# Weight-chunk loading and its high/low float32r split moved from the Sync queue and VectorE to GpSimd DMAs with an accumulating DMA

A Trainium2 kernel in Tile, reviewed for correctness before it was run.

## The reference

~~~python
import math
import jax, jax.numpy as jnp
from jax import lax
import numpy as np
D_MODEL = 1024
BATCH = 1
SEQ = 512
DEPTH = 2
HEAD_DIM = 64
BLOCK = 128
LRU_WIDTH = D_MODEL // 2
LRU_BLOCKS = 8
LRU_BLOCK = LRU_WIDTH // LRU_BLOCKS
CONV_WIDTH = 4
LRU_C = 8.0
FOX_HEADS = (D_MODEL // 2) // HEAD_DIM
DIL_HEADS = (D_MODEL // 2) // HEAD_DIM
DIL_PATTERN = ((128, 1), (512, 4), (2048, 16))
SWA_Q_HEADS = (D_MODEL // 2) // HEAD_DIM
SWA_KV_HEADS = 2
SWA_WINDOW = 128
MEM_LEN = 256
XA_HEADS = 4
XA_HEAD_DIM = D_MODEL // XA_HEADS
D_FF = 4 * D_MODEL
ROPE_THETA = 10000.0
EPS = 1e-6
N_EVEN = (DEPTH + 1) // 2
N_ODD = DEPTH // 2
FOX_W = FOX_HEADS * HEAD_DIM
DIL_W = DIL_HEADS * HEAD_DIM
SWA_QW = SWA_Q_HEADS * HEAD_DIM
SWA_KW = SWA_KV_HEADS * HEAD_DIM
AB_IN = 2 * LRU_WIDTH + 3 * FOX_W + FOX_HEADS
AB_MIX = LRU_WIDTH + FOX_W
CD_IN = 3 * DIL_W + SWA_QW + 2 * SWA_KW
CD_MIX = DIL_W + SWA_QW
kernel_name = "hybrid_rglru_fox_dilated_swa_trunk"
def rmsnorm(x, g):
    xf = x.astype(jnp.float32)
    y = xf * lax.rsqrt(jnp.mean(xf * xf, axis=-1, keepdims=True) + EPS)
    return (y * g.astype(jnp.float32)).astype(x.dtype)
def rope(x, pos):
    half = x.shape[-1] // 2
    inv = ROPE_THETA ** (-jnp.arange(half, dtype=jnp.float32) / half)
    ang = pos.astype(jnp.float32)[:, None] * inv[None, :]
    cos = jnp.cos(ang)[None, :, None, :]
    sin = jnp.sin(ang)[None, :, None, :]
    xf = x.astype(jnp.float32)
    x1, x2 = xf[..., :half], xf[..., half:]
    return jnp.concatenate([x1 * cos - x2 * sin, x2 * cos + x1 * sin], axis=-1).astype(x.dtype)
def causal_depthwise_conv(u, w, b):
    out = lax.conv_general_dilated(
        u, w[:, None, :].astype(u.dtype), window_strides=(1,),
        padding=[(CONV_WIDTH - 1, 0)], dimension_numbers=("NWC", "WIO", "NWC"),
        feature_group_count=u.shape[-1])
    return out + b.astype(u.dtype)
def _linear_recurrence_combine(e1, e2):
    a1, b1 = e1
    a2, b2 = e2
    return a1 * a2, a2 * b1 + b2
def rg_lru(u, w_a, b_a, w_i, b_i, lam):
    bsz, s, c = u.shape
    uf = u.astype(jnp.float32)
    ub = uf.reshape(bsz, s, LRU_BLOCKS, LRU_BLOCK)
    r = jax.nn.sigmoid(jnp.einsum("bsgc,gcd->bsgd", ub, w_a.astype(jnp.float32)).reshape(bsz, s, c) + b_a.astype(jnp.float32))
    i = jax.nn.sigmoid(jnp.einsum("bsgc,gcd->bsgd", ub, w_i.astype(jnp.float32)).reshape(bsz, s, c) + b_i.astype(jnp.float32))
    log_a = -LRU_C * r * jax.nn.softplus(-lam.astype(jnp.float32))
    a = jnp.exp(log_a)
    x_in = jnp.sqrt(-jnp.expm1(2.0 * log_a)) * (i * uf)
    _, h = lax.associative_scan(_linear_recurrence_combine, (a, x_in), axis=1)
    return h.astype(u.dtype)
def forgetting_attention(q, k, v, log_f):
    s_len = q.shape[1]
    scale = q.shape[-1] ** -0.5
    c = jnp.cumsum(log_f, axis=1).transpose(0, 2, 1)
    outs = []
    for blk in range(s_len // BLOCK):
        q0, q1 = blk * BLOCK, (blk + 1) * BLOCK
        sc = jnp.einsum("bqhd,bkhd->bhqk", q[:, q0:q1], k[:, :q1]).astype(jnp.float32) * scale
        bias = c[:, :, q0:q1, None] - c[:, :, None, :q1]
        mask = jnp.arange(q0, q1)[:, None] >= jnp.arange(q1)[None, :]
        p = jax.nn.softmax(jnp.where(mask, sc + bias, -jnp.inf), axis=-1)
        outs.append(jnp.einsum("bhqk,bkhd->bqhd", p, v[:, :q1].astype(jnp.float32)))
    return jnp.concatenate(outs, axis=1).astype(q.dtype)
def banded_partial(q, k, v, max_dist):
    n, l, hk, g, dh = q.shape
    nb = -(-l // BLOCK)
    lp = nb * BLOCK
    pad = lp - l
    qb = jnp.pad(q, ((0, 0), (0, pad), (0, 0), (0, 0), (0, 0))).reshape(n, nb, BLOCK, hk, g, dh)
    kp = jnp.pad(k, ((0, 0), (BLOCK, pad), (0, 0), (0, 0))).reshape(n, nb + 1, BLOCK, hk, dh)
    vp = jnp.pad(v, ((0, 0), (BLOCK, pad), (0, 0), (0, 0))).reshape(n, nb + 1, BLOCK, hk, dh)
    kb = jnp.concatenate([kp[:, :-1], kp[:, 1:]], axis=2)
    vb = jnp.concatenate([vp[:, :-1], vp[:, 1:]], axis=2)
    sc = jnp.einsum("nbqhgd,nbkhd->nbhgqk", qb, kb).astype(jnp.float32) * dh ** -0.5
    qpos = jnp.arange(BLOCK)[:, None] + BLOCK
    kpos = jnp.arange(2 * BLOCK)[None, :]
    dist = qpos - kpos
    blk = jnp.arange(nb)[:, None, None]
    valid = (dist >= 0) & (dist <= max_dist) & (blk * BLOCK - BLOCK + kpos >= 0)
    sc = jnp.where(valid[None, :, None, None], sc, -jnp.inf)
    m = jnp.max(sc, axis=-1)
    p = jnp.exp(sc - m[..., None])
    den = jnp.sum(p, axis=-1)
    num = jnp.einsum("nbhgqk,nbkhd->nbqhgd", p, vb.astype(jnp.float32)).reshape(n, lp, hk, g, dh)[:, :l]
    m = m.transpose(0, 1, 4, 2, 3).reshape(n, lp, hk, g)[:, :l]
    den = den.transpose(0, 1, 4, 2, 3).reshape(n, lp, hk, g)[:, :l]
    return num, m, den
def dilated_attention(q, k, v):
    bsz, s, h, dh = q.shape
    nums, ms, dens = [], [], []
    for window, dil in DIL_PATTERN:
        l = s // dil
        def to_classes(t):
            return t.reshape(bsz, l, dil, h, dh).transpose(0, 2, 1, 3, 4).reshape(bsz * dil, l, h, dh)
        num, m, den = banded_partial(to_classes(q)[:, :, :, None, :], to_classes(k), to_classes(v), window // dil)
        nums.append(num[:, :, :, 0].reshape(bsz, dil, l, h, dh).transpose(0, 2, 1, 3, 4).reshape(bsz, s, h, dh))
        ms.append(m[..., 0].reshape(bsz, dil, l, h).transpose(0, 2, 1, 3).reshape(bsz, s, h))
        dens.append(den[..., 0].reshape(bsz, dil, l, h).transpose(0, 2, 1, 3).reshape(bsz, s, h))
    m_tot = ms[0]
    for m in ms[1:]:
        m_tot = jnp.maximum(m_tot, m)
    num_tot = sum(nm * jnp.exp(m - m_tot)[..., None] for nm, m in zip(nums, ms))
    den_tot = sum(dn * jnp.exp(m - m_tot) for dn, m in zip(dens, ms))
    return (num_tot / den_tot[..., None]).astype(q.dtype)
def sliding_window_sink_attention(q, k, v, sink):
    bsz, s, hq, dh = q.shape
    hk = k.shape[2]
    g = hq // hk
    num, m, den = banded_partial(q.reshape(bsz, s, hk, g, dh), k, v, SWA_WINDOW - 1)
    sink_g = sink.astype(jnp.float32).reshape(hk, g)
    m2 = jnp.maximum(m, sink_g)
    w = jnp.exp(m - m2)
    out = num * w[..., None] / (den * w + jnp.exp(sink_g - m2))[..., None]
    return out.reshape(bsz, s, hq, dh).astype(q.dtype)
def mixer_rglru_fox(h, w_in, conv_w, conv_b, w_a, b_a, w_i, b_i, lam, b_f, w_out):
    bsz, s, _ = h.shape
    z = h @ w_in
    u, gate, q, k, v, f_logit = jnp.split(
        z, [LRU_WIDTH, 2 * LRU_WIDTH, 2 * LRU_WIDTH + FOX_W, 2 * LRU_WIDTH + 2 * FOX_W, 2 * LRU_WIDTH + 3 * FOX_W], axis=-1)
    y_a = rg_lru(causal_depthwise_conv(u, conv_w, conv_b), w_a, b_a, w_i, b_i, lam) * jax.nn.gelu(gate)
    log_f = jax.nn.log_sigmoid(f_logit.astype(jnp.float32) + b_f.astype(jnp.float32))
    shp = (bsz, s, FOX_HEADS, HEAD_DIM)
    y_b = forgetting_attention(q.reshape(shp), k.reshape(shp), v.reshape(shp), log_f).reshape(bsz, s, FOX_W)
    return jnp.concatenate([y_a, y_b], axis=-1) @ w_out
def mixer_dilated_swa(h, w_in, sink, w_out):
    bsz, s, _ = h.shape
    pos = jnp.arange(s)
    z = h @ w_in
    qc, kc, vc, qd, kd, vd = jnp.split(
        z, [DIL_W, 2 * DIL_W, 3 * DIL_W, 3 * DIL_W + SWA_QW, 3 * DIL_W + SWA_QW + SWA_KW], axis=-1)
    dshp = (bsz, s, DIL_HEADS, HEAD_DIM)
    y_c = dilated_attention(rope(qc.reshape(dshp), pos), rope(kc.reshape(dshp), pos), vc.reshape(dshp))
    kshp = (bsz, s, SWA_KV_HEADS, HEAD_DIM)
    y_d = sliding_window_sink_attention(rope(qd.reshape(bsz, s, SWA_Q_HEADS, HEAD_DIM), pos),
                                        rope(kd.reshape(kshp), pos), vd.reshape(kshp), sink)
    return jnp.concatenate([y_c.reshape(bsz, s, DIL_W), y_d.reshape(bsz, s, SWA_QW)], axis=-1) @ w_out
def memory_cross_attention(h, mem, g_mem, w_q, w_kv, w_o):
    bsz, s, _ = h.shape
    mem_n = rmsnorm(mem, g_mem)
    q = (h @ w_q).reshape(bsz, s, XA_HEADS, XA_HEAD_DIM)
    k, v = jnp.split(mem_n @ w_kv, 2, axis=-1)
    k = k.reshape(bsz, -1, XA_HEADS, XA_HEAD_DIM)
    v = v.reshape(bsz, -1, XA_HEADS, XA_HEAD_DIM)
    sc = jnp.einsum("bqhd,bkhd->bhqk", q, k).astype(jnp.float32) * XA_HEAD_DIM ** -0.5
    p = jax.nn.softmax(sc, axis=-1)
    o = jnp.einsum("bhqk,bkhd->bqhd", p, v.astype(jnp.float32)).astype(h.dtype)
    return o.reshape(bsz, s, D_MODEL) @ w_o
def squared_relu_mlp(h, w_up, w_down):
    return jnp.square(jax.nn.relu(h @ w_up)) @ w_down
def setup_inputs(seed: int = 0) -> dict:
    key = jax.random.key(seed)
    ks = iter(jax.random.split(key, 40))
    f32 = jnp.float32
    def nrm(shape, scale):
        return scale * jax.random.normal(next(ks), shape, f32)
    def gain(shape):
        return 1.0 + 0.05 * jax.random.normal(next(ks), shape, f32)
    a8 = jax.random.uniform(next(ks), (N_EVEN, LRU_WIDTH), f32, 0.9, 0.999)
    a0 = a8 ** (1.0 / LRU_C)
    lru_lambda = jnp.log(a0) - jnp.log1p(-a0)
    return {
        "x": nrm((BATCH, SEQ, D_MODEL), 1.0),
        "mem": nrm((BATCH, MEM_LEN, D_MODEL), 1.0),
        "ab_norm": gain((N_EVEN, D_MODEL)),
        "ab_w_in": nrm((N_EVEN, D_MODEL, AB_IN), D_MODEL ** -0.5),
        "ab_conv_w": nrm((N_EVEN, CONV_WIDTH, LRU_WIDTH), CONV_WIDTH ** -0.5),
        "ab_conv_b": nrm((N_EVEN, LRU_WIDTH), 0.05),
        "lru_w_a": nrm((N_EVEN, LRU_BLOCKS, LRU_BLOCK, LRU_BLOCK), LRU_BLOCK ** -0.5),
        "lru_b_a": nrm((N_EVEN, LRU_WIDTH), 0.05),
        "lru_w_i": nrm((N_EVEN, LRU_BLOCKS, LRU_BLOCK, LRU_BLOCK), LRU_BLOCK ** -0.5),
        "lru_b_i": nrm((N_EVEN, LRU_WIDTH), 0.05),
        "lru_lambda": lru_lambda,
        "fox_b_f": jax.random.uniform(next(ks), (N_EVEN, FOX_HEADS), f32, 1.0, 4.0),
        "ab_w_out": nrm((N_EVEN, AB_MIX, D_MODEL), AB_MIX ** -0.5),
        "cd_norm": gain((N_ODD, D_MODEL)),
        "cd_w_in": nrm((N_ODD, D_MODEL, CD_IN), D_MODEL ** -0.5),
        "cd_sink": nrm((N_ODD, SWA_Q_HEADS), 0.5),
        "cd_w_out": nrm((N_ODD, CD_MIX, D_MODEL), CD_MIX ** -0.5),
        "xa_norm": gain((DEPTH, D_MODEL)),
        "xa_mem_norm": gain((DEPTH, D_MODEL)),
        "xa_w_q": nrm((DEPTH, D_MODEL, D_MODEL), D_MODEL ** -0.5),
        "xa_w_kv": nrm((DEPTH, D_MODEL, 2 * D_MODEL), D_MODEL ** -0.5),
        "xa_w_o": nrm((DEPTH, D_MODEL, D_MODEL), D_MODEL ** -0.5),
        "mlp_norm": gain((DEPTH, D_MODEL)),
        "mlp_w_up": nrm((DEPTH, D_MODEL, D_FF), D_MODEL ** -0.5),
        "mlp_w_down": nrm((DEPTH, D_FF, D_MODEL), D_FF ** -0.5),
        "final_norm": gain((D_MODEL,)),
    }
def reference(x, mem, ab_norm, ab_w_in, ab_conv_w, ab_conv_b, lru_w_a, lru_b_a, lru_w_i, lru_b_i,
              lru_lambda, fox_b_f, ab_w_out, cd_norm, cd_w_in, cd_sink, cd_w_out,
              xa_norm, xa_mem_norm, xa_w_q, xa_w_kv, xa_w_o, mlp_norm, mlp_w_up, mlp_w_down, final_norm):
    h = x
    for layer in range(DEPTH):
        j = layer // 2
        if layer % 2 == 0:
            h = h + mixer_rglru_fox(rmsnorm(h, ab_norm[j]), ab_w_in[j], ab_conv_w[j], ab_conv_b[j],
                                    lru_w_a[j], lru_b_a[j], lru_w_i[j], lru_b_i[j], lru_lambda[j],
                                    fox_b_f[j], ab_w_out[j])
        else:
            h = h + mixer_dilated_swa(rmsnorm(h, cd_norm[j]), cd_w_in[j], cd_sink[j], cd_w_out[j])
        h = h + memory_cross_attention(rmsnorm(h, xa_norm[layer]), mem, xa_mem_norm[layer],
                                       xa_w_q[layer], xa_w_kv[layer], xa_w_o[layer])
        h = h + squared_relu_mlp(rmsnorm(h, mlp_norm[layer]), mlp_w_up[layer], mlp_w_down[layer])
    return rmsnorm(h, final_norm)
_drawn_inputs = setup_inputs
def setup_inputs(seed=0):
    import zlib
    import numpy as np
    out = dict(_drawn_inputs(seed))
    spreads = {}
    factors = {'lru_b_a': 8.0,
     'lru_b_i': 8.0,
     'cd_norm': 4.137,
     'cd_sink': 37.099,
     'xa_norm': 8.0,
     'xa_mem_norm': 5.948}
    for name, (base, spread) in spreads.items():
        noise = np.random.default_rng([zlib.crc32(name.encode()), seed]).standard_normal(out[name].shape)
        drawn = base * np.exp(spread * noise) if base else spread * noise
        out[name] = __import__('jax').numpy.asarray(drawn.astype(out[name].dtype))
    for name, factor in factors.items():
        out[name] = (out[name] * factor).astype(out[name].dtype)
    return out
~~~

## The kernel before

This version passed the check below.

Parts that the change does not touch are left out, as marked.

~~~python
import math
from contextlib import ExitStack
import numpy as np
import concourse.bass as bass
import concourse.tile as tile
from concourse import mybir
F32 = mybir.dt.float32
F32R = mybir.dt.float32r
BF16 = mybir.dt.bfloat16
AF = mybir.ActivationFunctionType
ALU = mybir.AluOpType
AX = mybir.AxisListType
PSUM = bass.MemoryType.PSUM
S = 512
D = 1024
MEM = 256
EPS = 1e-6
NEG = -1e30
_COLS = {}
_N = 0
for _name, _w in [
    ("ab_norm", 8), ("cd_norm", 8), ("xa_norm", 16), ("xa_mem_norm", 16), ("mlp_norm", 16),
    ("final_norm", 8), ("conv_w", 16), ("conv_b", 4), ("b_a", 4), ("b_i", 4), ("lam", 4),
    ("b_f", 8), ("sink", 8),
]:
    _COLS[_name] = _N
    _N += _w
NPAR = _N
def build(ctx, tc, a):
    nc = tc.nc
    V, A, G, T, SY = nc.vector, nc.scalar, nc.gpsimd, nc.tensor, nc.sync
    cst = ctx.enter_context(tc.tile_pool(name="cst", bufs=1))
    big = ctx.enter_context(tc.tile_pool(name="big", bufs=1))
    wp = ctx.enter_context(tc.tile_pool(name="wp", bufs=3))
    wk = ctx.enter_context(tc.tile_pool(name="wk", bufs=1))
    sm = ctx.enter_context(tc.tile_pool(name="sm", bufs=4))
    psm = ctx.enter_context(tc.tile_pool(name="psm", bufs=4, space=PSUM))
    pss = ctx.enter_context(tc.tile_pool(name="pss", bufs=2, space=PSUM))
    pst = ctx.enter_context(tc.tile_pool(name="pst", bufs=1, space=PSUM))
    BUFS = {"hgh": 8, "hgl": 8, "acth": 8, "actl": 8, "qkh": 4, "qkl": 4, "v": 4,
            "kv": 8, "pth": 4, "ptl": 4}
    cnt = [0]
    def t2k(tag, dt=F32, shape=None):
        cnt[0] += 1
        return wk.tile(shape or [128, 512], dt, tag=tag, name=f"{tag}_{cnt[0]}", bufs=BUFS[tag])
    def pair_v():
        t = t2k("v", F32R, [128, 1024])
        return t[:, :512], t[:, 512:]
    def pmm():
        cnt[0] += 1
        return psm.tile([128, 512], F32, tag="mm", name=f"mm_{cnt[0]}", bufs=3)
    def psc():
        cnt[0] += 1
        return pss.tile([128, 512], F32, tag="s", name=f"s_{cnt[0]}", bufs=2)
    def ptr():
        cnt[0] += 1
        return pst.tile([128, 512], F32, tag="t", name=f"t_{cnt[0]}", bufs=2)
    def ppv():
        cnt[0] += 1
        return pst.tile([128, 512], F32, tag="pv", name=f"pv_{cnt[0]}", bufs=1)
    def small(w, tag="sm", bufs=6, dt=F32):
        cnt[0] += 1
        return sm.tile([128, w], dt, tag=f"{tag}{w}", name=f"{tag}_{cnt[0]}", bufs=bufs)
    par = cst.tile([128, NPAR], F32, name="par")
    SY.dma_start(out=par, in_=a["par"])
    def col(name, i):
        c = _COLS[name] + i
        return par[:, c:c + 1]
    hT = big.tile([128, 8, S], F32, name="hT")
    started = []
    fraw = cst.tile([128, 8, 8], F32, name="fraw")
    first = wp.tile([128, 1024], F32, tag="wr", name="wr_first", bufs=2)
    for e in range(8):
        SY.dma_start(out=hT[:, e, :], in_=a["xT"][e * 128:(e + 1) * 128, :])
        if e == 4:
            SY.dma_start(out=fraw, in_=a["f_w"])
        if e in (0, 2):
            c = slice(e * 256, e * 256 + 512)
            SY.dma_start(out=first[:, c], in_=a["ab_w_in"][0][:, c])
    ident = cst.tile([128, 128], F32, name="ident")
    SY.dma_start(out=ident, in_=a["ident"])
    ones = cst.tile([128, 2], F32R, name="ones")
    G.memset(ones.bitcast(F32), 1.0)
    warm = small(4, tag="warm", bufs=1)
    A.activation(out=warm[:, 0:2], in_=ones.bitcast(F32), func=AF.Exp)
    ready, now = {}, [0.0]
    def step(c, f, need=(), give=()):
        return (c, f, need, give)
    def emit(s):
        c, f, need, give = s
        now[0] = max([now[0], *(ready[x] for x in need)])
        f()
        now[0] += c
        for x, late in give:
            ready[x] = now[0] + late
    def run(steps):
        for s in steps:
            emit(s)
    def merge(*lists):
        tot = [max(sum(s[0] for s in x), 1e-9) for x in lists]
        at = [0] * len(lists)
        done = [0.0] * len(lists)
        while True:
            left = [i for i in range(len(lists)) if at[i] < len(lists[i])]
            if not left:
                return
            when = {i: max([0.0, *(ready.get(x, 1e9) for x in lists[i][at[i]][2])]) for i in left}
            can = [i for i in left if when[i] <= now[0]]
            if can:
                i = min(can, key=lambda i: (done[i] + 0.5 * lists[i][at[i]][0]) / tot[i])
            else:
                i = min(left, key=lambda i: when[i])
                assert when[i] < 1e8, lists[i][at[i]][2]
            s = lists[i][at[i]]
            at[i] += 1
            done[i] += s[0]
            emit(s)
    def hi_lo(hi, lo, src, scale=None):
        if scale is None:
            A.activation(out=hi, in_=src, func=AF.Copy)
            V.tensor_tensor(out=lo, in0=src, in1=hi.bitcast(F32), op=ALU.subtract)
        else:
            A.activation(out=hi, in_=src, func=AF.Copy, scale=scale)
            V.scalar_tensor_tensor(out=lo, in0=src, scalar=scale, in1=hi.bitcast(F32),
                                   op0=ALU.mult, op1=ALU.subtract)
    def chunk(src):
        cnt[0] += 1
        i = cnt[0]
        started.append(i)
        with tc.high_priority(100 if len(started) > 4 else 0):
            raw = wp.tile([128, 1024], F32, tag="wr", name=f"wr_{i}", bufs=2)
            h = wp.tile([128, 1024], F32R, tag="wh", name=f"wh_{i}", bufs=3)
            lo = wp.tile([128, 1024], F32R, tag="wl", name=f"wl_{i}", bufs=3)
            SY.dma_start(out=raw, in_=src)
            hi_lo(h, lo, raw)
        return h, lo
    def mm3(ps, wh, wl, xh, xl, start, stop):
        T.matmul(ps, lhsT=wh, rhs=xh, start=start, stop=False)
        T.matmul(ps, lhsT=wh, rhs=xl, start=False, stop=False)
        T.matmul(ps, lhsT=wl, rhs=xh, start=False, stop=stop)
    def proj(src, xs, after, n=S, ks=range(8), need=(), give=(), bank=None):
        st = {}
        def f(k):
            def g():
                if not st:
                    st["ps"] = (bank or pmm)()[:, :n]
                    st["w"] = [c.rearrange("p (k m) -> p k m", k=8) for c in (src if type(src) is tuple else chunk(src))]
                h, lo = st["w"]
                mm3(st["ps"], h[:, k, :], lo[:, k, :], xs[k][0], xs[k][1], k == ks[0], k == ks[-1])
                if k == ks[-1]:
                    after(st["ps"])
            return g
        return [step(0.65 * n / S, f(k), need[k] if len(need) == 8 else need if k == ks[0] else (), give if k == ks[-1] else ()) for k in ks]
    def proj2(src, xs, k0, afters, need=(), banks=None):
        st = {}
        def f(e, k):
            def g():
                if "w" not in st:
                    st["w"] = [c.rearrange("p (e k m) -> p e k m", e=2, k=4) for c in chunk(src)]
                if k == 0:
                    st[e] = (banks[e] if banks else pmm)()
                h, lo = st["w"]
                x = xs[k0 + k]
                mm3(st[e], h[:, e, k, :], lo[:, e, k, :], x[0], x[1], k == 0, k == 3)
                if k == 3:
                    afters[e](st[e])
            return g
        return [step(0.65, f(e, k), need[k] if need else ()) for e in range(2) for k in range(4)]
    def proj_v(srcs, xs, out, nb, store, give=()):
        st = {}
        def f(kk, k2):
            def g():
                if not st:
                    st["ps"] = [pmm() for _ in range(min(nb, 3))] + [psc() for _ in range(nb - 3)]
                if k2 == 0:
                    st["w"] = [c.rearrange("p (k m) -> p k m", k=2) for c in chunk(srcs[kk])]
                h, lo = st["w"]
                k = 2 * kk + k2
                for b in range(nb):
                    c = slice(b * 128, (b + 1) * 128)
                    xh, xl = xs[k][0][:, c], xs[k][1][:, c]
                    T.matmul(st["ps"][b], lhsT=xh, rhs=h[:, k2, :], start=k == 0, stop=False)
                    T.matmul(st["ps"][b], lhsT=xh, rhs=lo[:, k2, :], start=False, stop=False)
                    T.matmul(st["ps"][b], lhsT=xl, rhs=h[:, k2, :], start=False, stop=k == 7)
                if k == 7:
                    for b in range(nb):
                        out.append(store(b, st["ps"][b]))
            return g
        return [step(0.65 * nb, f(kk, k2), (), give if (kk, k2) == (3, 1) else ()) for kk in range(4) for k2 in range(2)]
    def split_h(e, gname, gi):
        h, lo = t2k("hgh", F32R), t2k("hgl", F32R)
        hi_lo(h, lo, hT[:, e, :], scale=col(gname, gi))
        return h, lo
    class Stats:
        def __init__(self, nb=4, late=False):
            cnt[0] += 1
            self.late = late
            self.nb, self.n, self.i = nb, nb * 128, cnt[0]
        def square(self, out, src, eng):
            if eng is A:
                A.activation(out=out, in_=src, func=AF.Square)
            else:
                eng.tensor_tensor(out=out, in0=src, in1=src, op=ALU.mult)
        def add(self, e, src, sq=A, eng=G):
            n = self.n
            if e == 0:
                self.ssq = wk.tile([128, S], F32, tag="ssq", name=f"ssq_{self.i}", bufs=1)[:, :n]
                self.square(self.ssq, src, sq)
            else:
                q = wk.tile([128, S], F32, tag="sq", name=f"sq_{self.i}_{e}", bufs=2)[:, :n]
                self.square(q, src, sq)
                eng.tensor_tensor(out=self.ssq, in0=self.ssq, in1=q, op=ALU.add)
                if e == 7 - self.late:
                    self.a = (t2k("kv", F32R)[:, :n], t2k("kv", F32R)[:, :n])
                    hi_lo(self.a[0], self.a[1], self.ssq)
        def last(self, src, c):
            n = src.shape[1]
            x = (t2k("kv", F32R)[:, :n], t2k("kv", F32R)[:, :n])
            A.activation(out=x[0], in_=src, func=AF.Square)
            q = wk.tile([128, S], F32, tag="sq", name=f"sq_{self.i}_{c}", bufs=2)[:, :n]
            V.tensor_tensor(out=q, in0=src, in1=src, op=ALU.mult)
            V.tensor_tensor(out=x[1], in0=q, in1=x[0].bitcast(F32), op=ALU.subtract)
            return x
        def rstd(self, b0=0, nb=None, more=()):
            nb = nb or self.nb
            ps = ptr()
            parts = [(x, b0) for x in self.a] + [(x, 0) for x in more]
            for b in range(nb):
                for i, (x, o) in enumerate(parts):
                    T.matmul(ps[:, 2 * b:2 * b + 2], lhsT=x[:, (o + b) * 128:(o + b + 1) * 128], rhs=ones,
                             start=i == 0, stop=i == len(parts) - 1)
            ms = small(4)
            V.tensor_scalar(out=ms[:, :nb], in0=ps[:, :2 * nb].rearrange("p (b t) -> p b t", t=2)[:, :, 0],
                            scalar1=1.0 / D, scalar2=EPS, op0=ALU.mult, op1=ALU.add)
            self.r = small(4, tag="rstd")
            G.tensor_tensor(out=self.r[:, :nb], in0=ms[:, :nb], in1=half_neg[:, :nb], op=ALU.pow)
            return self.r
    half_neg = cst.tile([128, 4], F32, name="half_neg")
    G.memset(half_neg, -0.5)
    def spread(r, nb=4):
        ps = ptr()
        for b in range(nb):
            T.matmul(ps[:, b * 128:(b + 1) * 128], lhsT=r[:, b:b + 1].to_broadcast([128, 128]),
                     rhs=ident, start=True, stop=True)
        return ps
    Rt = cst.tile([128, S], F32, name="Rt")
    def log1p_of(out, e, w, tag):
        d = small(w, tag=tag)
        V.tensor_scalar(out=d, in0=e, scalar1=2.0, scalar2=None, op0=ALU.add)
        V.reciprocal(out=d, in_=d)
        V.tensor_tensor(out=d, in0=d, in1=e, op=ALU.mult)
        d2 = small(w, tag=tag)
        V.tensor_tensor(out=d2, in0=d, in1=d, op=ALU.mult)
        acc = small(w, tag=tag)
        V.tensor_scalar(out=acc, in0=d2, scalar1=1.0 / 17, scalar2=1.0 / 15, op0=ALU.mult, op1=ALU.add)
        for n in (13, 11, 9, 7, 5, 3, 1):
            V.tensor_tensor(out=acc, in0=acc, in1=d2, op=ALU.mult)
            V.tensor_scalar(out=acc, in0=acc, scalar1=1.0 / n, scalar2=None, op0=ALU.add)
        V.tensor_tensor(out=acc, in0=acc, in1=d, op=ALU.mult)
        V.tensor_scalar(out=out, in0=acc, scalar1=2.0, scalar2=None, op0=ALU.mult)
    def abs_of(out, z, w, tag):
        V.tensor_scalar(out=out, in0=z, scalar1=-1.0, scalar2=None, op0=ALU.mult)
        V.tensor_tensor(out=out, in0=out, in1=z, op=ALU.max)
    def soft(p, i, ps, bias, dens, sink=None):
        w = bias.shape[1]
        nm = small(1, tag="nm")
        V.tensor_tensor_reduce(out=p, in0=ps[:, :w], in1=bias, scale=-0.125,
                               scalar=3.0e38 if sink is None else sink[1],
                               op0=ALU.add, op1=ALU.min, accum_out=nm)
        A.activation(out=p, in_=p, func=AF.Exp, scale=-1.0, bias=nm, accum_out=dens[:, i:i + 1])
        if sink is not None:
            es = small(1, tag="es")
            A.activation(out=es, in_=sink[0], func=AF.Exp, bias=nm)
            V.tensor_tensor(out=dens[:, i:i + 1], in0=dens[:, i:i + 1], in1=es, op=ALU.add)
        V.reciprocal(out=dens[:, i:i + 1], in_=dens[:, i:i + 1])
        G.tensor_scalar(out=p, in0=p, scalar1=dens[:, i:i + 1], scalar2=1.0, op0=ALU.mult, op1=ALU.mult)
    def to_pt(blocks, n):
        ps = ptr()
        for src, c in blocks:
            T.transpose(ps[:, c:c + 128], src, ident)
        h, lo = t2k("pth", F32R), t2k("ptl", F32R)
        hi_lo(h[:, :n], lo[:, :n], ps[:, :n])
        return h, lo
    def v_parts(t, src, scale=None):
        g = src.shape[1] // 64
        o = t.rearrange("p (g t c) -> p g t c", g=g, t=2)
        hi_lo(o[:, :, 0, :], o[:, :, 1, :], src.rearrange("p (g c) -> p g c", g=g), scale)
    def q_parts(f):
        x = (t2k("qkh", F32R), t2k("qkl", F32R))
        for hh in range(2):
            own, other = slice(64 * hh, 64 * hh + 64), slice(64 - 64 * hh, 128 - 64 * hh)
            A.activation(out=x[hh][own, :], in_=f[own, :], func=AF.Copy)
            V.tensor_tensor(out=x[hh][other, :], in0=f[own, :], in1=x[hh][own, :].bitcast(F32), op=ALU.subtract)
        return x
    def k_parts(f):
        x = (t2k("qkh", F32R), t2k("qkl", F32R))
        lo = (t2k("acth", F32R), t2k("actl", F32R))
        for hh in range(2):
            own, other = slice(64 * hh, 64 * hh + 64), slice(64 - 64 * hh, 128 - 64 * hh)
            A.activation(out=x[hh][own, :], in_=f[own, :], func=AF.Copy)
            A.activation(out=x[hh][other, :], in_=f[own, :], func=AF.Copy)
            for r in (own, other):
                V.tensor_tensor(out=lo[hh][r, :], in0=f[own, :], in1=x[hh][own, :].bitcast(F32), op=ALU.subtract)
        return x, lo
    sums = {}
    def evac_head(y, hh, ps):
        t = t2k("kv")
        A.activation(out=t[0:64, :], in_=ps[64:128, :], func=AF.Copy)
        if hh == 0:
            sums["y"] = t2k("kv")
        o = sums["y"]
        V.tensor_tensor(out=o[64 * hh:64 * hh + 64, :], in0=ps[0:64, :], in1=t[0:64, :], op=ALU.add)
        if hh:
            hi_lo(y[0], y[1], sums.pop("y"))
    class Head:
        def __init__(self, name, hh, qk, vs, bias, y, mask_diag=None, window=False, sink=None, need_s=(),
                     need_v=(), give_s=(), give_y=()):
            self.name, self.need_s, self.need_v, self.give_s, self.give_y = name, need_s, need_v, give_s, give_y
            self.hh, self.qk, self.vs, self.bias, self.y = hh, qk, vs, bias, y
            self.mask, self.window, self.sink = mask_diag, window, sink
            self.k0 = [max(0, i - 1) if window else 0 for i in range(4)]
            self.w = [128 * (i + 1 - self.k0[i]) for i in range(4)]
            self.off = [sum(self.w[:i]) for i in range(4)]
        def score(self, i):
            if i == 3:
                cnt[0] += 1
                self.P = wk.tile([128, 1280], F32, tag="p", name=f"p_{cnt[0]}", bufs=2)
                self.den = small(4, tag="den", bufs=4)
                self.bias_of = self.bias()
            q, k = self.qk()
# ... lines 331 to 377 left out
    def add_h(e, ps):
        V.tensor_tensor(out=hT[:, e, :], in0=hT[:, e, :], in1=ps, op=ALU.add)
    def new_h(e, gname, gi, hg, st):
        if gname is not None:
            hg.append(split_h(e, gname, gi + e))
        st.add(e, hT[:, e, :])
    def out_half(src, ys, half, then=None, need=(), late=None):
        def after(e):
# ... lines 386 to 405 left out
    def mixer0():
        st = Stats()
        hg = []
        fw = cst.tile([128, 8, 16], F32R, name="fw")
        w0 = tuple(wp.tile([128, 1024], F32R, tag=t, name=f"{t}_first", bufs=3) for t in ("wh", "wl"))
        for e in range(8):
            hg.append(split_h(e, "ab_norm", e))
            if e in (0, 2):
                c = slice(e * 256, e * 256 + 512)
                hi_lo(w0[0][:, c], w0[1][:, c], first[:, c])
            if e == 5:
                hi_lo(fw[:, :, 0:8], fw[:, :, 8:16], fraw)
                w1 = chunk(a["ab_w_in"][1])
        sp4 = cst.tile([128, 4], F32, name="sp4")
        sp8 = cst.tile([128, 4], F32, name="sp8")
        def softplus():
# ... lines 422 to 424 left out
            el = small(4, tag="lru")
            A.activation(out=el, in_=al, func=AF.Exp, scale=-1.0)
            sp = small(4, tag="lru")
            log1p_of(sp, el, 4, "lru")
            ml = small(4, tag="lru")
            V.tensor_scalar(out=ml, in0=lam, scalar1=-1.0, scalar2=0.0, op0=ALU.mult, op1=ALU.max)
            V.tensor_tensor(out=sp, in0=sp, in1=ml, op=ALU.add)
            V.tensor_scalar(out=sp4, in0=sp, scalar1=4.0, scalar2=None, op0=ALU.mult)
            V.tensor_scalar(out=sp8, in0=sp, scalar1=-8.0, scalar2=None, op0=ALU.mult)
        psu, us, gates, rs_, is_, gs, ys = {}, {}, {}, {}, {}, {}, []
        gw = []
        def conv(b):
            u = t2k("kv")
            V.tensor_tensor(out=u, in0=psu.pop(b), in1=Rt, op=ALU.mult)
            uc = t2k("kv")
            A.activation(out=uc, in_=u, func=AF.Identity, scale=col("conv_w", 12 + b), bias=col("conv_b", b))
            for sft in (1, 2, 3):
                V.scalar_tensor_tensor(out=uc[:, sft:], in0=u[:, :S - sft], scalar=col("conv_w", (3 - sft) * 4 + b),
                                       in1=uc[:, sft:], op0=ALU.mult, op1=ALU.add)
            uh, ul = t2k("pth", F32R), t2k("ptl", F32R)
            hi_lo(uh, ul, uc)
            us[b] = (uc, uh, ul)
        def gate(b):
# ... lines 448 to 463 left out
        def recur():
# ... lines 465 to 467 left out
            for b in range(4):
                th, r = t2k("kv"), rs_[b]
                A.activation(out=th, in_=r, func=AF.Tanh, scale=sp4[:, b:b + 1])
                A.activation(out=r, in_=r, func=AF.Exp, scale=sp8[:, b:b + 1])
                V.scalar_tensor_tensor(out=th, in0=r, scalar=1.0, in1=th, op0=ALU.add, op1=ALU.mult)
                V.tensor_scalar(out=r, in0=th, scalar1=-1.0, scalar2=1.0, op0=ALU.mult, op1=ALU.add)
                V.scalar_tensor_tensor(out=th, in0=r, scalar=1.0, in1=th, op0=ALU.add, op1=ALU.mult)
                mv.append(th)
            for b in range(4):
                A.activation(out=mv[b], in_=mv[b], func=AF.Sqrt)
            for b in range(4):
                V.tensor_tensor(out=mv[b], in0=mv[b], in1=is_[b], op=ALU.mult)
                V.tensor_tensor_scan(out=mv[b], data0=rs_[b], data1=mv[b], initial=0.0, op0=ALU.mult, op1=ALU.add)
                V.tensor_tensor(out=mv[b], in0=mv[b], in1=gs[b], op=ALU.mult)
                y = (t2k("acth", F32R), t2k("actl", F32R))
                hi_lo(y[0], y[1], mv[b])
                ys.append(y)
        def stash(b):
# ... lines 486 to 491 left out
        def f_proj():
# ... lines 493 to 496 left out
            fx["t"] = t2k("kv")
            A.activation(out=fx["t"][:16, :], in_=ps[:16, :], func=AF.Copy)
        def f_log():
            with tc.high_priority(400):
                f_log_()
        def f_log_():
# ... lines 503 to 505 left out
            f2 = small(64, tag="f2", bufs=1)
            A.activation(out=f2, in_=ps[:, :64], func=AF.Copy)
            z = small(32, tag="f", bufs=6)
            f3 = f2.rearrange("p (b t h) -> p b t h", b=4, t=2)
            z3 = z.rearrange("p (b h) -> p b h", b=4)
            V.tensor_tensor(out=z3, in0=f3[:, :, 0, :], in1=f3[:, :, 1, :], op=ALU.add)
            V.tensor_tensor(out=z3, in0=z3, in1=st.r.rearrange("p (b o) -> p b o", o=1).to_broadcast([128, 4, 8]),
                            op=ALU.mult)
            bf = par[:, _COLS["b_f"]:_COLS["b_f"] + 8].rearrange("p (o h) -> p o h", o=1).to_broadcast([128, 4, 8])
            V.tensor_tensor(out=z3, in0=z3, in1=bf, op=ALU.add)
            az = small(32, tag="f", bufs=6)
            abs_of(az, z, 32, "f")
            A.activation(out=az, in_=az, func=AF.Exp, scale=-1.0)
            lf = small(32, tag="f", bufs=6)
            log1p_of(lf, az, 32, "f")
            V.scalar_tensor_tensor(out=lf, in0=z, scalar=0.0, in1=lf, op0=ALU.min, op1=ALU.subtract)
            fx["lf"] = tuple(small(32, tag=f"lf{i}", bufs=1, dt=F32R) for i in range(2))
            hi_lo(*fx["lf"], lf)
        ch = cst.tile([128, S], F32R, tag="chdm", name="ch")
        G.memset(ch.bitcast(F32), 0.0)
        self_ = cst.tile([128, 8], F32, name="self")
        sel = cst.tile([128, 8], F32R, name="sel")
        identb = cst.tile([128, 128], BF16, name="identb")
        cmask = cst.tile([128, 128], BF16, name="cmask")
        def consts():
            trif, tri_ = (wk.tile([128, 1280], t, tag="p", name=f"tri_{t}", bufs=2) for t in (F32, F32R))
            SY.dma_start(out=trif[:, :S], in_=a["tri"])
            V.tensor_copy(tri_[:, :S], trif[:, :S])
            fx["tri"] = tri_
            SY.dma_start(out=self_, in_=a["sel"])
            V.tensor_copy(sel, self_)
            V.tensor_copy(identb, ident)
            cmf = t2k("kv")[:, :128]
            SY.dma_start(out=cmf, in_=a["cmask"])
            V.tensor_copy(cmask, cmf)
        def f_sum():
            ps = pmm()
            for b in range(4):
                for i, part in enumerate(fx["lf"]):
                    T.matmul(ps[:8, b * 128:], lhsT=part[:, b * 8:(b + 1) * 8], rhs=fx["tri"][:, :S - b * 128],
                             start=(b == 0 and i == 0), stop=(b == 3 and i == 1))
            A.activation(out=ch[0:8, :], in_=ps[:8, :], func=AF.Copy, scale=-8.0)
            V.scalar_tensor_tensor(out=ch[32:40, :], in0=ps[:8, :], scalar=-8.0, in1=ch[0:8, :].bitcast(F32),
                                   op0=ALU.mult, op1=ALU.subtract)
        def bias(head):
            def f():
                ps = psc()
                T.matmul(ps, lhsT=sel[:, head:head + 1].to_broadcast([128, 128]), rhs=ch, start=True, stop=True)
                B = t2k("kv")
                A.activation(out=B, in_=ps, func=AF.Copy)
                return lambda i: B[:, :128 * (i + 1)]
            return f
# ... lines 558 to 571 left out
        for e in range(8):
            st.add(e, hT[:, e, :], sq=G, eng=V)
        run(proj(w1, hg, stash(1)))
        run(u_proj(2))
# ... lines 576 to 578 left out
        run(u_proj(3, psc))
        A.activation(out=Rt, in_=spread(st.r), func=AF.Copy)
        conv(0)
        conv(1)
# ... lines 583 to 614 left out
    Rm = cst.tile([128, MEM], F32, name="Rm")
    def mem_tiles():
        for e in range(8):
            if e % 2 == 0:
                m = t2k("kv")
                SY.dma_start(out=m.rearrange("p (k s) -> p k s", k=2),
                             in_=a["memT"][e * 128:(e + 2) * 128, :].rearrange("(k p) s -> p k s", p=128))
            yield e, m[:, (e % 2) * MEM:(e % 2 + 1) * MEM]
    ms = Stats(nb=2)
    mems = mem_tiles()
    def mem_stats(e0, e1):
        def f():
            for e, m in mems:
                ms.add(e, m)
                if e == e1 - 1:
                    return
        return step(0.0, f)
    def mem_spread():
        A.activation(out=Rm, in_=spread(ms.r, nb=2)[:, :MEM], func=AF.Copy)
    def mem_parts(li):
        out = []
        for e, m in mem_tiles():
# ... lines 637 to 639 left out
            V.scalar_tensor_tensor(out=m, in0=m, scalar=col("xa_mem_norm", li * 8 + e), in1=Rm,
                                   op0=ALU.mult, op1=ALU.mult)
            hi_lo(h[:, c], lo[:, c], m)
            out.append((h[:, c], lo[:, c]))
        return out
    def cross(li, hg, st, mp):
        vv, ks, qs, sc, os_ = {0: [], 1: []}, {}, {}, {}, []
        def v_proj(hp):
            def store(b, ps):
                tags = ("kv", "kv") if hp == 0 else ("pth", "ptl")
                o = (t2k(tags[0], F32R), t2k(tags[1], F32R))
                hi_lo(o[0], o[1], ps)
                return o
            return proj_v(a["xa_v"][(li * 2 + hp) * 4:(li * 2 + hp) * 4 + 4], mp, vv[hp], 2, store,
                          give=[(("xv", hp), 2.5)])
        def k_proj(h):
            def after(d):
                def f(ps):
                    if d == 0:
                        ks[h] = (t2k("kv", F32R), t2k("kv", F32R))
                    hi_lo(ks[h][0][:, d * MEM:(d + 1) * MEM], ks[h][1][:, d * MEM:(d + 1) * MEM], ps)
                return f
            return [x for d in range(2) for x in proj(a["xa_k"][li * 8 + 2 * h + d], mp, after(d), n=MEM,
                                                      give=[(("xk", h, d), 2.0)])]
        def q_proj(h, after_h=None):
            need = () if after_h is None else [("xP", after_h, 1)]
            def after(ps):
                q = (t2k("qkh", F32R), t2k("qkl", F32R))
                hi_lo(q[0], q[1], ps)
                qs.setdefault(h, []).append(q)
            return [x for d in range(2) for x in proj(a["xa_q"][li * 8 + 2 * h + d], hg, after, need=need,
                                                      give=[(("xq", h, d), 2.0)])]
        def scale():
            st.rstd()
            sc["p"], sc["n"] = small(4, tag="r16"), small(4, tag="r16")
# ... lines 675 to 677 left out
        def score(h, i2):
            def f():
                if i2 == 0:
                    cnt[0] += 1
                    Ps[h] = wk.tile([128, 1280], F32, tag="p", name=f"p_{cnt[0]}", bufs=2)
# ... lines 683 to 694 left out
                for i in (2 * i2, 2 * i2 + 1):
                    c = slice((i % 2) * MEM, (i % 2 + 1) * MEM)
                    A.activation(out=Ps[h][:, i * MEM:(i + 1) * MEM], in_=ps[:, c], func=AF.Exp,
                                 scale=sc["p"][:, i:i + 1], bias=mx[:, i % 2:i % 2 + 1],
                                 accum_out=den[:, i % 2:i % 2 + 1])
                V.reciprocal(out=den, in_=den)
# ... lines 701 to 709 left out
        def pv(h, d):
            def f():
# ... lines 712 to 716 left out
                o = (t2k("acth", F32R), t2k("actl", F32R))
                hi_lo(o[0], o[1], po)
                os_.append(o)
            return f
# ... lines 721 to 728 left out
        run(q_proj(0))
        scale()
        run(q_proj(1))
        run(k_proj(0))
# ... lines 733 to 742 left out
    def mlp(li, hg, st0, gname, gi, st):
        nhg = []
        end = gname is None
        def after_up(qd, f, hid):
            def fn(ps):
# ... lines 748 to 754 left out
                if end and qd == 3:
                    t = t2k("kv")
                    V.tensor_tensor(out=t, in0=r, in1=Rt, op=ALU.mult)
                    V.tensor_tensor(out=r, in0=r, in1=t, op=ALU.mult)
                    A.activation(out=h, in_=r, func=AF.Copy)
                else:
                    A.activation(out=h, in_=r, func=AF.Square)
# ... lines 762 to 765 left out
        def after_down(qd, e):
            def fn(ps):
                if end and qd == 3:
                    add_h(e, ps)
                    st.add(e, hT[:, e, :])
                    A.activation(out=hT[:, e, :], in_=hT[:, e, :], func=AF.Copy, scale=col("final_norm", e))
                    return
                t = t2k("kv")
                V.tensor_tensor(out=t, in0=ps, in1=Rt, op=ALU.mult)
                V.tensor_tensor(out=hT[:, e, :], in0=hT[:, e, :], in1=t, op=ALU.add)
                if qd == 3:
                    new_h(e, gname, gi, nhg, st)
            return fn
        for qd in range(4):
            hid = []
            for f in range(8):
# ... lines 782 to 784 left out
                if qd == 0 and f == 2:
                    r2 = small(4, tag="r2")
                    V.tensor_tensor(out=r2, in0=st0.r, in1=st0.r, op=ALU.mult)
                    A.activation(out=Rt, in_=spread(r2), func=AF.Copy)
            for e in range(7 if end and qd == 3 else 8):
                run(proj(a["mlp_down"][(li * 4 + qd) * 8 + e], hid, after_down(qd, e)))
# ... lines 791 to 793 left out
    def finish(src, hid, st):
        w = chunk(src)
        out = a["out"].rearrange("(e p) s -> p e s", p=128)
        for i in range(2):
            c = slice(i * 256, (i + 1) * 256)
            x = [(h[:, c], lo[:, c]) for h, lo in hid]
            def after(ps, c=c, i=i):
                h7 = hT[:, 7, c]
                V.tensor_tensor(out=h7, in0=h7, in1=ps, op=ALU.add)
                st.rstd(2 * i, 2, st.last(h7, i))
                A.activation(out=h7, in_=h7, func=AF.Copy, scale=col("final_norm", 7))
                A.activation(out=Rt[:, c], in_=spread(st.r, nb=2)[:, :256], func=AF.Copy)
            run(proj(w, x, after, n=256))
        for i in range(2):
            c = slice(i * 256, (i + 1) * 256)
            for e in range(8):
                (G if e in (2, 5) else V).tensor_tensor(out=hT[:, e, c], in0=hT[:, e, c], in1=Rt[:, c], op=ALU.mult)
                if e % 2:
                    (SY if e % 4 == 1 else A).dma_start(out=out[:, e - 1:e + 1, c], in_=hT[:, e - 1:e + 1, c])
    def mixer1(hg, st):
        ready.clear()
        cosR = cst.tile([128, S], F32, name="cosR")
        SY.dma_start(out=cosR, in_=a["cos"])
        sinR = cst.tile([128, S], F32, name="sinR")
        SY.dma_start(out=sinR, in_=a["sin"])
        dm = cst.tile([128, S], F32, tag="chdm", name="dm")
        SY.dma_start(out=dm, in_=a["dmask"])
        sw = cst.tile([128, 256], F32, name="sw")
        SY.dma_start(out=sw, in_=a["smask"])
        nsink = small(8, tag="sink", bufs=1)
        V.tensor_scalar(out=nsink, in0=par[:, _COLS["sink"]:_COLS["sink"] + 8], scalar1=-1.0, scalar2=None,
                        op0=ALU.mult)
        def tables():
            st.rstd()
            A.activation(out=Rt, in_=spread(st.r), func=AF.Copy)
            V.tensor_tensor(out=cosR, in0=cosR, in1=Rt, op=ALU.mult)
            V.tensor_tensor(out=sinR, in0=sinR, in1=Rt, op=ALU.mult)
        qk, raws = {}, {}
        def rope_raw(name):
            def f(ps):
                raw = t2k("kv")
                A.activation(out=raw, in_=ps, func=AF.Copy)
                swp = t2k("kv")
                for b in range(4):
                    o = b ^ 1
                    SY.dma_start(out=swp[b * 32:(b + 1) * 32, :], in_=raw[o * 32:(o + 1) * 32, :])
                raws[name] = (raw, swp)
            return f
        def rope_fin(name):
            raw, swp = raws.pop(name)
            V.tensor_tensor(out=raw, in0=raw, in1=cosR, op=ALU.mult)
            V.tensor_tensor(out=swp, in0=swp, in1=sinR, op=ALU.mult)
            V.tensor_tensor(out=raw, in0=raw, in1=swp, op=ALU.add)
            qk[name] = k_parts(raw) if name[0] == "k" else q_parts(raw)
        def rope(c, name, need=()):
            fins.append(step(0.0, lambda: rope_fin(name), [("raw", name)], [(("qk", name), 3.0)]))
            return proj(a["cd_w_in"][c], hg, rope_raw(name), need=need, give=[(("raw", name), 5.0)])
        fins = []
        vd, vc = [], {}
        def v_proj(c, dst):
# ... lines 854 to 857 left out
            def tok():
# ... lines 859 to 861 left out
                if c == 13:
                    for i in range(2):
                        dst.append(wk.tile([128, S], F32R, tag="sq", name=f"vd_{i}", bufs=2))
                        v_parts(dst[-1], ps[:, i * 256:(i + 1) * 256])
                else:
                    dst.append(t2k("v", F32R, [128, 1024]))
                    v_parts(dst[0], ps)
            fins.append(step(0.45, tok, [("raw", c)], [(("v", c), 2.5)]))
            return proj(a["cd_w_in"][c], hg, after, give=[(("raw", c), 2.0)])
        ys = {}
        def y_of(p):
# ... lines 873 to 988 left out
def kernel(**x):
# ... lines 990 to 1041 left out
    for k, v in arrays.items():
        aps[k[3:]] = nc.dram_tensor(k, v.shape, mybir.dt.from_np(v.dtype), kind="ExternalInput").ap()
    aps["out"] = nc.dram_tensor("out_0", (D, S), F32, kind="ExternalOutput").ap()
# ... lines 1045 to 1049 left out
~~~

## The change

`chunk` loads a [128, 1024] block of fp32 weights and hands the projections a float32r high part and a float32r remainder. The new version loads the weights straight into the remainder tile `lo`, lets ScalarE round them into `h`, and lets ScalarE write `-h` into `nh`. A GpSimd DMA with `accum_op=ALU.add` then adds `nh` onto `lo`, leaving weight minus high part. This removes a 1024-column VectorE subtraction from every chunk.

~~~diff
--- before.py
+++ after.py
@@ -127,13 +127,15 @@
         cnt[0] += 1
         i = cnt[0]
         started.append(i)
         with tc.high_priority(100 if len(started) > 4 else 0):
-            raw = wp.tile([128, 1024], F32, tag="wr", name=f"wr_{i}", bufs=2)
             h = wp.tile([128, 1024], F32R, tag="wh", name=f"wh_{i}", bufs=3)
             lo = wp.tile([128, 1024], F32R, tag="wl", name=f"wl_{i}", bufs=3)
-            SY.dma_start(out=raw, in_=src)
-            hi_lo(h, lo, raw)
+            G.dma_start(out=lo, in_=src.bitcast(F32R))
+            A.activation(out=h, in_=lo.bitcast(F32), func=AF.Copy)
+            nh = wp.tile([128, 1024], F32, tag='wr', name=f'wn_{i}', bufs=2)
+            A.activation(out=nh, in_=h.bitcast(F32), func=AF.Copy, scale=-1.0)
+            G.dma_start(out=lo, in_=nh.bitcast(F32R), accum_op=ALU.add)
         return h, lo
     def mm3(ps, wh, wl, xh, xl, start, stop):
         T.matmul(ps, lhsT=wh, rhs=xh, start=start, stop=False)
         T.matmul(ps, lhsT=wh, rhs=xl, start=False, stop=False)
~~~

## The check

The check is the build for the chip, then a run in the instruction-level simulator with its race detector on. The run must end, and the outputs must be finite and agree with the reference within bounds. The ways it can end:

A. it passes
B. a data race: two accesses to the same memory (SBUF, PSUM or DRAM) that nothing orders, a PSUM bank conflict among them
C. a semaphore race: a wait that different increments can meet, or an increment or clear that is not ordered with a wait and can change what the wait sees
D. deadlock or hang: instructions wait on each other for ever, whether the build finds the cycle, the simulator stops, or the run times out
E. NaN or inf turns up in an output or on the way
F. wrong values: finite, but they differ from the reference by more than the check allows
G. a read of memory that was never written or still holds another tile's data, or an access out of bounds
H. the build refuses the kernel: no space, an operand or instruction that the hardware rules do not allow, or a check of the builder such as low-precision accumulation
I. the chip stops the program with an error

## The review, before the run

**Order on `lo`.** The writers and readers are the load, the ScalarE read for `h`, the accumulating DMA, then the matmuls. All are accesses to one pool tile, so Tile orders them. The chain also holds by data: `h` needs the load, `nh` needs `h`, and the second DMA needs `nh`. The accumulate's hidden read of `lo` therefore comes after the load has landed. The matmuls read `lo` after its last writer. Safe.

**`nh` and tag `wr`.** There are two slots, shared with `wr_first`. `wr_first` is last read by `hi_lo(w0[0][:, c], w0[1][:, c], first[:, c])` at e = 2, before `chunk(a["ab_w_in"][1])` at e = 5. Each `nh` is released when its accumulating DMA ends. Safe.

**Slots of `wh` and `wl`.** There are three each, and `wh_first`/`wl_first` come first as before. Within each tag the first writes still follow the order of the `chunk` calls, and both parts are held until the last matmul of the chunk. The lifetime of `lo` now starts at the load, earlier than before. No later chunk can take a slot that an earlier one needs, so no cycle appears.

**GpSimd queue.** It now issues two DMAs per chunk beside the `pow` in `rstd`, the normalisation in `soft` and the sums in `Stats.add`. A DMA held for a slot can delay those. The queue follows the scheduler's order, in which the release is already placed, so this costs time only.

**Shapes and engine rules.** Source and tile are both [128, 1024] with 4-byte elements. Accumulate and cast both need the GpSimd queue, and both DMAs use `G`. No PSUM is involved, and each DMA names each destination element once. Whether the builder accepts an accumulate into a float32r destination is not shown by any line here, so a refusal remains possible.

**Numerics: the place that deserves the least trust.** Everything depends on `G.dma_start(out=lo, in_=src.bitcast(F32R))` being a bit-exact load. The `bitcast` makes the two dtypes look equal. The Trainium skill's page "DMA: Bandwidth & Descriptors" says that a float32r source is read as float32, so a float32r destination always casts. The load is then a conversion from fp32 to float32r, and `lo` receives round(w), not w.

With w the weight and r(w) its float32r rounding, the steps become:
- After the load, `lo = r(w)`.
- `h = r(lo) = r(r(w)) = r(w)`.
- `nh = -r(w)`.
- After the accumulate, `lo = r(w) - r(w) = 0`.

The remainder w − r(w) is lost before anything reads it. The old code kept w in an F32 tile, `raw`, and subtracted from that, so `lo` held the true remainder.

In `mm3`, the product `T.matmul(ps, lhsT=wl, rhs=xh, ...)` then adds zero, and `proj_v` loses its `rhs=lo` product in the same way. Every projection except the one using `w0` runs on weights rounded once. The three-product scheme is meant to leave only the lo·lo term, so the error moves from second order to first order in the float32r rounding.

The inputs magnify this. `xa_norm` is scaled by 8 and `xa_mem_norm` by 5.948. With unit-scale projections, cross-attention logits then have a spread near 8 · 5.948 ≈ 48. A relative error δ in the logits becomes about 48δ in the exponent, in two layers, and the residual stream carries it on. The result stays finite.

This would pass if the simulator moves float32r bytes unchanged in a DMA, or if the bounds tolerate singly rounded weights. The care spent on splitting every operand argues against loose bounds. The F32 tiles followed by `V.tensor_copy(tri_[:, :S], trif[:, :S])` and `V.tensor_copy(sel, self_)` show that elsewhere the kernel keeps float32r conversion on a compute engine.

**Uninitialised reads, NaN.** `lo`, `h` and `nh` are fully written before use, and there is no new division or exponent.

Chances: A 0.24, B 0.02, C 0.01, D 0.03, E 0.01, F 0.50, G 0.01, H 0.17, I 0.01.

Forecast: F

## The result

The version gave wrong values.

~~~text
output 0 (1, 512, 1024): relative error 2.155e-02 (under 2e-2 is asked for); farthest at (0, 147, 843): -1.025530457496643 for -0.4437050223350525
~~~

## The repair

A later version passed the same check. Against the failing version:

~~~diff
--- before.py
+++ after.py
@@ -122,25 +122,25 @@
         else:
             A.activation(out=hi, in_=src, func=AF.Copy, scale=scale)
             V.scalar_tensor_tensor(out=lo, in0=src, scalar=scale, in1=hi.bitcast(F32),
                                    op0=ALU.mult, op1=ALU.subtract)
     def chunk(src):
         cnt[0] += 1
         i = cnt[0]
         started.append(i)
         with tc.high_priority(100 if len(started) > 4 else 0):
+            raw = wp.tile([128, 1024], F32, tag="wr", name=f"wr_{i}", bufs=2)
             h = wp.tile([128, 1024], F32R, tag="wh", name=f"wh_{i}", bufs=3)
             lo = wp.tile([128, 1024], F32R, tag="wl", name=f"wl_{i}", bufs=3)
-            G.dma_start(out=lo, in_=src.bitcast(F32R))
-            A.activation(out=h, in_=lo.bitcast(F32), func=AF.Copy)
-            nh = wp.tile([128, 1024], F32, tag='wr', name=f'wn_{i}', bufs=2)
-            A.activation(out=nh, in_=h.bitcast(F32), func=AF.Copy, scale=-1.0)
-            G.dma_start(out=lo, in_=nh.bitcast(F32R), accum_op=ALU.add)
+            SY.dma_start(out=raw, in_=src)
+            A.activation(out=h, in_=raw, func=AF.Copy)
+            A.activation(out=lo, in_=h.bitcast(F32), func=AF.Copy, scale=-1.0)
+            G.dma_start(out=lo, in_=raw, accum_op=ALU.add)
         return h, lo
     def mm3(ps, wh, wl, xh, xl, start, stop):
         T.matmul(ps, lhsT=wh, rhs=xh, start=start, stop=False)
         T.matmul(ps, lhsT=wh, rhs=xl, start=False, stop=False)
         T.matmul(ps, lhsT=wl, rhs=xh, start=False, stop=stop)
     def proj(src, xs, after, n=S, ks=range(8), need=(), give=(), bank=None):
         st = {}
         def f(k):
             def g():
~~~

## Why

The fault is in `chunk`: the unrounded weight is never kept in an fp32 tile, and the float32r tile `lo` is the only SBUF tile that is meant to hold it.

`G.dma_start(out=lo, in_=src.bitcast(F32R))` names float32r on both sides. The Trainium skill's page "DMA: Bandwidth & Descriptors" says that a float32r source is taken as float32, so a float32r destination is always a cast. The `bitcast` does not turn the transfer into a raw copy. With w the fp32 weight and r(w) its float32r rounding, the steps are:

- The load leaves `lo` = r(w).
- `A.activation(out=h, in_=lo.bitcast(F32), func=AF.Copy)` gives `h` = r(r(w)) = r(w).
- `A.activation(out=nh, in_=h.bitcast(F32), func=AF.Copy, scale=-1.0)` gives `nh` = -r(w).
- The accumulate leaves `lo` = r(w) - r(w) = 0, where w - r(w) was needed.

In `mm3` the product with `lhsT=wl` then adds zero, and so does the `rhs=lo[:, k2, :]` product in `proj_v`. Every weight that comes through `chunk` acts as a singly rounded float32r weight. The weights split by `hi_lo` from `first` and from `fraw` keep their remainder.

Nothing is unordered, unwritten or infinite, so the first thing to object is the comparison. The relative error is 2.155e-02 where under 2e-2 is asked for. That narrow miss suits a loss of precision better than misplaced data. The worst element is off by about 0.58. Cross-attention logits with a spread near 8 · 5.948 ≈ 48 can turn a small relative error into a visible change of the softmax. No run isolates that amplification.

The repair loads into `raw`, an F32 tile, with `SY.dma_start(out=raw, in_=src)`, so w survives in full. `h` is then r(w), and `A.activation(out=lo, in_=h.bitcast(F32), func=AF.Copy, scale=-1.0)` writes -r(w), which float32r already holds exactly. `G.dma_start(out=lo, in_=raw, accum_op=ALU.add)` adds the unrounded w. What it writes into `lo` is the small difference. This is a cure: the same check passes, and by these steps the remainder is there again.

The pass shows one more thing. Had the accumulate rounded its fp32 source before the add, `lo` would again be r(w) - r(w) = 0. If the failing `lo` was zero, as reasoned above, the repair would then have given the same error, so in the simulator the rounding does not remove the remainder on that side.

The move of the load back to the Sync queue looks incidental, since an F32 to F32 load involves no cast; the same load on `G` was not run. Dropping `nh` is not the cure in itself. It follows from starting `lo` at -h, and it frees the `wr` tag for `raw`.

The evidence does not settle which step lost the low bits. If the load had been exact but the accumulate had rounded the old contents of `lo` on reading them, the result would also be zero, and the repair avoids that too. The skill page supports the cast at the load. No dump of `lo` is shown. A dump of `lo` after the load and again after the accumulate would tell the two apart.

## On a chip

The same loss is to be expected on a chip: the skill page describes the cast as the DMA's own behaviour, and a weight rounded at the load cannot be recovered by later instructions. The harm would be less accurate results with no error raised. No chip run is shown, and the page does not give the rounding bit by bit. Nor does it say whether an accumulating DMA on a chip rounds an fp32 source before the add, on which the repair depends.

## The review in hindsight

The forecast was right. The deciding step was to distrust `in_=src.bitcast(F32R)` as a bit-exact load and carry r(w) through four lines until `lo` came to zero. Comparing with the old F32 tile `raw` then showed that nothing held w any more.

Two flaws are real but small. "Every projection except the one using `w0`" is too broad: `hi_lo(fw[:, :, 0:8], fw[:, :, 8:16], fraw)` also splits from an fp32 tile outside `chunk`, so those weights keep their remainder as well.

The review also placed the loss only at the load. It did not ask whether the accumulate might round the float32r contents of `lo` when it reads them, which would give the same zero. The doubt about an accumulate into a float32r destination being refused is closed by the runs: the failing version was built and simulated, and the repair keeps such a destination.

## What to carry to other kernels

When a value is split into a rounded part and a remainder, check that the unrounded value stays in a full-precision tile until the remainder has been formed. A DMA into a float32r tile is a cast even when the source is bitcast to float32r, so it is no place to park the original. For an in-place remainder, starting the narrow tile at the negated rounded part, which it holds exactly, and adding the full-precision value last passed here in the simulator. Check that the accumulating DMA does not round its source before the add, since that would leave zero again.
